# A change to a kernel

A Trainium2 kernel in Tile for eight cores. Each change is traced through the code before it is run; then its result is given, and at the end why.

## The inputs

From the reference program:

~~~python
D_MODEL = 1024
BATCH = 1
SEQ = 256
DEPTH = 1
DEC_BATCH = 1
DEC_SEQ = 512
PAST_LEN = 128
HEAD_DIM = 64
A_GROUPS = 4
A_WIDTH = A_GROUPS * HEAD_DIM
CHUNK = 128
B_HEADS = 4
B_WIDTH = B_HEADS * 2 * HEAD_DIM
C_HEADS = 4
C_WIDTH = C_HEADS * HEAD_DIM
MIX_WIDTH = A_WIDTH + B_WIDTH + C_WIDTH
IN_WIDTH = 2 * A_WIDTH + 3 * B_WIDTH + 3 * C_WIDTH
GRID_W = 64
NA_ROWS_MAX = 8
NA_COLS = 16
RPB_ROWS = 2 * NA_ROWS_MAX - 1
RPB_COLS = 2 * NA_COLS - 1
D_FF = ((8 * D_MODEL // 3 + 255) // 256) * 256
DEEPNORM_ALPHA = (2 * DEPTH) ** 0.25
DEEPNORM_BETA = (8 * DEPTH) ** -0.25
LN_EPS = 1e-5
Q_BLOCK = 128
kernel_name = 'hybrid_gmlp_diffattn_natten_encoder'
_first_inputs = setup_float32
_narrow_inputs = setup_float32
~~~

The reference program's inputs, by name, type and shape, before any split over the cores:

~~~text
x_prompt: bfloat16 [1, 256, 1024]
x_sample: bfloat16 [1, 512, 1024]
w_in: bfloat16 [1, 1024, 2816]
w_out: bfloat16 [1, 1024, 1024]
a_ln_g: bfloat16 [1, 256]
a_ln_b: bfloat16 [1, 256]
a_w_s: bfloat16 [1, 4, 128, 128]
a_b_s: bfloat16 [1, 4, 128]
b_lambda_q1: bfloat16 [1, 64]
b_lambda_k1: bfloat16 [1, 64]
b_lambda_q2: bfloat16 [1, 64]
b_lambda_k2: bfloat16 [1, 64]
b_subln_g: bfloat16 [1, 128]
c_rpb: bfloat16 [1, 4, 15, 31]
w_gate: bfloat16 [1, 1024, 2816]
w_up: bfloat16 [1, 1024, 2816]
w_down: bfloat16 [1, 2816, 1024]
ln_g: bfloat16 [1, 2, 1024]
ln_b: bfloat16 [1, 2, 1024]
~~~

## The kernel

This version passes the check below.

~~~python
import numpy as np
from concourse import mybir
import concourse.bass as bass
from concourse.libnrt import PhysicalAddress, get_dma_mask_from_physical, logical_to_physical_core_id
NARMS = 128
NCONST = 200
BF = mybir.dt.bfloat16
F32 = mybir.dt.float32
U32 = mybir.dt.uint32
I32 = mybir.dt.int32
NWARM = 5
ACT = mybir.ActivationFunctionType
ALU = mybir.AluOpType
HG = ("core_b", "hbm")
ALPHA = 2.0 ** 0.25
EPS = 1e-5
def input_shard_spec():
    return {
        "x_prompt": (None, "core_a", None),
        "x_sample": (None, "core_a", None),
        "w_gate": (None, None, HG),
        "w_up": (None, None, HG),
        "a_ln_g": (None, HG),
        "a_ln_b": (None, HG),
        "a_w_s": (None, HG, None, None),
        "a_b_s": (None, HG, None),
        "c_rpb": (None, HG, None, None),
    }
def const_table():
    p = np.arange(128)
    q = p % 64
    st = np.clip(q - 8, 0, 48)[:, None]
    k = np.arange(64)[None, :]
    tab = np.zeros((8, 128, NCONST), np.float32)
    tab[:, :, 0:64] = np.where((k >= st) & (k < st + 16), 0.0, -1e30)
    tab[:, :, 64:192] = 8.0 * np.eye(128)[::-1]
    for r in range(8):
        s, h = r // 4, r % 4
        f = -8.0 * 2.0 ** (-2.0 * (h + 1))
        tab[r, :, 192:197] = [-f, f, f * (2 * s - 1), 256 * f, 128 * f]
    return tab
def split_mask(src, dsts):
    free = 0xFFFF
    per = 16 // len(dsts)
    res = {}
    masks = [get_dma_mask_from_physical(src, d) for d in dsts]
    for i in sorted(range(len(dsts)), key=lambda i: bin(masks[i]).count("1")):
        mine = [e for e in range(16) if (masks[i] & free) >> e & 1][:per]
        m = sum(1 << e for e in mine)
        free &= ~m
        res[i] = m
    return [res[i] for i in range(len(dsts))]
def gather_masks(src, dst, n):
    m = get_dma_mask_from_physical(src, dst)
    es = [e for e in range(16) if m >> e & 1]
    return [sum(1 << e for e in es[i::n]) for i in range(n)]
def kernel(tc, ins, outs):
    nc = tc.nc
    pool_e = nc.gpsimd
    SYNC = mybir.DependencyInfo(mybir.DependencyClass.Sync, mybir.DependencyReason.DATA)
    NOSYNC = mybir.DependencyInfo(mybir.DependencyClass.NoSync, mybir.DependencyReason.DATA)
    class InOrder:
        def __init__(self, eng):
            self.eng, self.last = eng, None
        def __getattr__(self, name):
            fn = getattr(self.eng, name)
            def call(*a, **k):
                r = fn(*a, **k)
                ins = getattr(r, "ins", None)
                if ins is not None:
                    if self.last is not None:
                        tc.add_manual_dep(ins, self.last.name, NOSYNC)
                    self.last = ins
                return r
            return call
    sp, act, dve, pe = InOrder(nc.sync), InOrder(nc.scalar), InOrder(nc.vector), InOrder(nc.tensor)
    const_d = nc.inline_tensor(const_table())
    scr = nc.dram_tensor("rpb_scr", [3, 384], BF)
    with tc.sbuf_pool(name="sb", bufs=1) as pool, tc.psum_pool(name="pp", bufs=8) as pp:
        def T(shape, dt, name):
            return pool.tile(shape, dt, name=name, tag=name)
        def PS(dt=F32):
            return pp.tile([128, 512 if dt == F32 else 1024], dt, name="ps", tag="ps")
        x = T([128, 3, 1024], BF, "x")
        wi = T([128, 8, 704], BF, "wi")
        rrow = T([1, 3, 384], BF, "rrow")
        ws = T([128, 128], BF, "ws")
        brow = T([5, 128], BF, "brow")
        lrow = T([33, 128], BF, "lrow")
        gab = T([128, 2, 64], BF, "gab")
        cst = T([128, 192], F32, "cst")
        slo = T([128, 5], F32, "slo")
        trev = T([128, 3, 6, 64], BF, "trev")
        rp = ins["c_rpb"][0]
        xs_d = ins["x_sample"][0].rearrange("(a p) f -> p a f", p=128)
        warm = T([128, 512], BF, "warm")
        dve.memset(warm[:].bitcast(U32), 0)
        dve.memset(rrow[:].bitcast(U32), 0)
        dve.memset(brow[:], 0.0)
        i0 = T([128, 384], F32, "i0")
        pool_e.iota(i0[:], pattern=[[-1, 384]], base=128, channel_multiplier=1, allow_small_or_imprecise_dtypes=True)
        sp.dma_start(out=x[:, 0, :], in_=ins["x_prompt"][0])
        act.dma_start(out=x[:, 1, :], in_=xs_d[:, 0])
        act.dma_start(out=x[:, 2, :], in_=xs_d[:, 1])
        act.preload_act_table(ACT.Gelu_apprx_tanh)
        pid = nc.sync.partition_id()
        hh = pid % 4
        win = ins["w_in"][0].rearrange("(k p) f -> p k f", p=128)
        pida = nc.scalar.partition_id()
        ssa = pida // 4
        def wload(o, off, n):
            return sp.dma_start(out=wi[:, :, o:o + n], in_=win[:, :, bass.ds(hh * n + off, n)])
        CA, CKB, CQK, CV, CQB = 0, 128, 256, 384, 576
        wload(CKB, 1024, 128)
        wload(CQK, 2048, 64)
        act.dma_start(out=slo[:], in_=const_d[bass.ds(pida, 1), :, 192:197].rearrange("a p f -> (a p) f"))
        act.dma_start(out=rrow[:, 0, 64:64 + 217], in_=rp[0:1, 4:11, :].rearrange("a d c -> a (d c)"))
        act.dma_start(out=rrow[:, 1, 64:64 + 217].rearrange("a (d c) -> a d c", d=7), in_=rp[0:1, bass.ds((1 - ssa) * 8, 7), :])
        act.dma_start(out=rrow[:, 2, 64:64 + 93].rearrange("a (d c) -> a d c", d=3), in_=rp[0:1, bass.ds((2 - ssa) * 4, 3), :])
        wload(CQK + 64, 2304, 64)
        wload(CA, 0, 64)
        wload(CA + 64, 256, 64)
        wload(CQB, 512, 128)
        lam_names = ["b_lambda_q1", "b_lambda_k1", "b_lambda_q2", "b_lambda_k2"]
        for i, nm_ in enumerate(lam_names[:2]):
            sp.dma_start(out=brow[i:i + 1, 0:64], in_=ins[nm_][:])
        def late_loads():
            act.dma_start(out=scr[:].rearrange("w f -> (w f)").rearrange("(a f) -> a f", a=1), in_=rrow[:].rearrange("a w f -> a (w f)"))
        def later_loads(ev):
            d = wload(CV, 1536, 128)
            tc.add_manual_dep(d.ins, ev.ins.name, SYNC)
            wload(CV + 128, 2560, 64)
            for i, nm_ in enumerate(lam_names):
                if i > 1:
                    sp.dma_start(out=brow[i:i + 1, 0:64], in_=ins[nm_][:])
            sp.dma_start(out=brow[4:5, :], in_=ins["a_b_s"][0])
            sp.dma_start(out=cst[:], in_=const_d[bass.ds(pid, 1), :, 0:192].rearrange("a p f -> (a p) f"))
            for i, nm_ in enumerate(["a_ln_g", "a_ln_b"]):
                sp.dma_start(out=gab[:, i, :], in_=bass.AP(ins[nm_][:].tensor, offset=ins[nm_][:].offset, ap=[[0, 128], [1, 64]]))
            for w in range(3):
                for qb in range(2):
                    sp.dma_start(out=trev[64 * qb:64 * qb + 64, w], in_=bass.AP(scr[:].tensor, offset=w * 384 + 16 + 31 * qb, ap=[[1, 64], [31, 6], [1, 64]]))
            sp.dma_start(out=ws[:], in_=ins["a_w_s"][0, 0])
            sp.dma_start(out=lrow[32:33, :], in_=ins["b_subln_g"][:])
            sp.dma_start(out=lrow[0:16, :], in_=ins["ln_g"][0].rearrange("n (k p) -> (n k) p", p=128))
            sp.dma_start(out=lrow[16:32, :], in_=ins["ln_b"][0].rearrange("n (k p) -> (n k) p", p=128))
            load_bulk(13)
        wo = T([128, 2, 4, 1024], BF, "wo")
        wo_d = ins["w_out"][0]
        wgu = T([128, 8, 1408], BF, "wgu")
        wg_d = ins["w_gate"][0].rearrange("(k p) f -> p k f", p=128)
        wu_d = ins["w_up"][0].rearrange("(k p) f -> p k f", p=128)
        wd = T([128, 22, 1024], BF, "wd")
        wd_d = ins["w_down"][0].rearrange("(r f) d -> r f d", r=4)
        bulk = []
        for r in range(0, 4, 2):
            bulk.append((wo[0:64, 1, r:r + 2], wo_d[768 + 64 * r:896 + 64 * r].rearrange("(r p) d -> p r d", p=64)))
            bulk.append((wo[64:128, 1, r:r + 2], wo_d[64 * r:64 * r + 128].rearrange("(r p) d -> p r d", p=64)))
        for r in range(4):
            bulk.append((wo[:, 0, r], wo_d[256 + 128 * r:384 + 128 * r]))
        for k in range(8):
            bulk.append((wgu[:, k, 0:704], wg_d[:, k]))
        for k in range(8):
            bulk.append((wgu[:, k, 768:1408], wu_d[:, k, 0:640]))
            if k % 4 == 3:
                bulk.append((wgu[:, k - 3:k + 1, 704:768], wu_d[:, k - 3:k + 1, 640:704]))
        for m in range(5):
            for r in range(4):
                for c in range(2):
                    bulk.append((wd[:, 4 * m + r, 512 * c:512 * c + 512], wd_d[r, 128 * m:128 * m + 128, 512 * c:512 * c + 512]))
        for r in range(4):
            bulk.append((wd[64 * (r & 1):64 * (r & 1) + 64, 20 + r // 2, :], wd_d[r, 640:704, :]))
        def load_bulk(n, ev=None):
            for _ in range(n):
                o_, i_ = bulk.pop(0)
                d = sp.dma_start(out=o_, in_=i_)
                if ev is not None:
                    tc.add_manual_dep(d.ins, ev.ins.name, SYNC)
                    ev = None
        fin = T([128, 6, 1024], BF, "fin")
        pool_e.memset(fin[:].bitcast(U32), 0)
        kvp = T([128, 384], BF, "kBp")
        kcp = T([64, 384], BF, "kCp")
        vp = T([128, 3, 192], BF, "vp")
        stR = T([128, 4, 6], F32, "stR")
        mR = T([128, 2, 4, 96], BF, "mR")
        x1R = [T([128, 4, n, 96], BF, f"x1R{c}") for c, n in enumerate((2, 3, 3))]
        rsR = T([128, 4, 96], F32, "rsR")
        hR = [T([128, 4, 2, 96], BF, f"hR{i}") for i in range(2)]
        hR4 = T([128, 4, 96], BF, "hR4")
        hR5 = T([128, 2, 96], BF, "hR5")
        pidg = pool_e.partition_id()
        hg = pidg % 4
        pswarm = PS()
        for i in range(NWARM):
            pe.matmul(pswarm[:], lhsT=warm[:, 0:128], rhs=warm[:], start=True, stop=True)
        ident = T([128, 128], BF, "ident")
        dve.tensor_scalar(out=ident[:], in0=i0[:, 128:256], scalar1=0.0, scalar2=None, op0=ALU.is_equal)
        onesk = T([128, 128], BF, "onesk")
        dve.memset(onesk[:], 1.0 / 1024)
        ones1 = T([128, 128], BF, "ones1")
        dve.memset(ones1[:], 1.0 / 128)
        onesb = T([128, 128], BF, "onesb")
        dve.memset(onesb[:], 1.0)
        onesf = T([64, 128], F32, "onesf")
        dve.memset(onesf[:], 1.0)
        eps = T([128, 1], F32, "eps")
        dve.memset(eps[:], EPS)
        shared = [kvp[:], kcp[:], vp[:], stR[:], mR[:], x1R[0][:], x1R[1][:], x1R[2][:], rsR[:], hR[0][:], hR[1][:], hR4[:], hR5[:], fin[:]]
        with tc.collective(replica_groups=[list(range(8))], shared_outs=shared, sems=17) as cc:
            sk, skc, sv, sst, smc, smb, sx1a, sx1b, sx1c, srs, sh0, sh1, sh2, *sf = cc.sems
            def arms():
                for arm in tc.SwitchCoreId([mybir.EngineType.Pool], n=NARMS):
                    me = arm.logical % 8
                    base = arm.logical - me
                    yield me, [logical_to_physical_core_id(base + r, arm.node_id_4, trn_type="TRN2") for r in range(8)]
            def send(me, ph, lst, sem, masks=None):
                ms = masks or split_mask(ph[me], [ph[r] for r, _, _ in lst])
                tr = []
                for (r, dst, src), m in zip(lst, ms):
                    pa = PhysicalAddress.from_phys(ph[r])
                    tr.append(bass.RemoteDMATransfer(dma_engine_mask=m, srcs=[src], dsts=[bass.Dst(dst, rid=pa.rid, pnc=pa.pnc, write_sem=sem.sem)]))
                cc.remote_dma_fused(tr)
            xT = T([128, 8, 384], BF, "xT")
            for t in range(3):
                ps = PS(BF)
                for k in range(8):
                    pe.transpose(ps[:, k * 128:k * 128 + 128], x[:, t, k * 128:k * 128 + 128], ident[:])
                v = ps[:].rearrange("p (k n) -> p k n", k=8)
                dve.tensor_copy(out=xT[:, 0:4, t * 128:t * 128 + 128], in_=v[:, 0:4, :])
                act.copy(out=xT[:, 4:8, t * 128:t * 128 + 128], in_=v[:, 4:8, :])
            late_loads()
            ali = T([128, 1408], F32, "ali")
            dve.tensor_scalar(out=ali[:, 0:384], in0=i0[:], scalar1=slo[:, 0:1], scalar2=None, op0=ALU.mult)
            dve.tensor_scalar(out=ali[:, 384:768], in0=i0[:], scalar1=slo[:, 2:3], scalar2=slo[:, 3:4], op0=ALU.mult, op1=ALU.add)
            dve.scalar_tensor_tensor(out=ali[:, 0:384], in0=i0[:], scalar=slo[:, 1:2], in1=ali[:, 0:384], op0=ALU.mult, op1=ALU.min)
            dve.tensor_scalar(out=ali[:, 768:896], in0=i0[:, 128:256], scalar1=slo[:, 2:3], scalar2=slo[:, 4:5], op0=ALU.mult, op1=ALU.add)
            def proj(col, n=128):
                ps = PS()
                for k in range(8):
                    pe.matmul(ps[:n, 0:384], lhsT=wi[:, k, col:col + n], rhs=xT[:, k, :], start=k == 0, stop=k == 7)
                return ps
            kB = T([128, 384], BF, "kB")
            ps = proj(CKB)
            later_loads(dve.tensor_copy(out=kB[:], in_=ps[:, 0:384]))
            qC = T([64, 384], BF, "qC")
            kC = T([64, 384], BF, "kC")
            ps = proj(CQK)
            act.copy(out=kC[:], in_=ps[64:128, 0:384])
            dve.tensor_copy(out=qC[:], in_=ps[0:64, 0:384])
            xres = T([128, 8, 96], BF, "xres")
            pool_e.tensor_copy(out=xres[:], in_=xT[:, :, bass.ds(hg * 96, 96)])
            u = T([128, 3, 64], F32, "u")
            vg = T([128, 3, 64], F32, "vg")
            st = T([128, 6], F32, "st")
            junk = T([128, 64], F32, "junk")
            psA = PS()
            for t in range(3):
                for k in range(8):
                    pe.matmul(psA[:, t * 128:t * 128 + 128], lhsT=xT[:, k, t * 128:t * 128 + 128], rhs=wi[:, k, CA:CA + 128], start=k == 0, stop=k == 7)
            for t in range(3):
                act.activation(out=vg[:, t, :], in_=psA[:, t * 128 + 64:t * 128 + 128], func=ACT.Gelu_apprx_tanh, accum_out=st[:, t:t + 1])
                dve.tensor_tensor_reduce(out=junk[:], in0=vg[:, t, :], in1=vg[:, t, :], scale=1.0, scalar=0.0, op0=ALU.mult, op1=ALU.add, accum_out=st[:, 3 + t:4 + t])
            act.activation(out=u[:], in_=psA[:, 0:384].rearrange("p (t c) -> p t c", t=3)[:, :, 0:64], func=ACT.Gelu_apprx_tanh)
            for me, ph in arms():
                g = me & 4
                send(me, ph, [(me ^ 4, kvp[:], kB[:])], sk)
                send(me, ph, [(me ^ 4, kcp[:], kC[:])], skc)
                send(me, ph, [(g + r, stR[:, me & 3, :], st[:]) for r in range(4)], sst)
            cc.wait_inc(sk, 8, acquire=[kvp[:]])
            cc.wait_inc(skc, 8, acquire=[kcp[:]])
            cc.wait_inc(sst, 16, acquire=[stR[:]])
            act.preload_act_table(ACT.Exp)
            flip = T([128, 128], BF, "flip")
            pool_e.tensor_copy(out=flip[:], in_=cst[:, 64:192])
            maskb = T([128, 64], BF, "maskb")
            pool_e.tensor_copy(out=maskb[:], in_=cst[:, 0:64])
            zero = T([128, 1], F32, "zero")
            dve.memset(zero[:], 0.0)
            qB = T([128, 384], BF, "qB")
            ps = proj(CQB)
            dve.tensor_copy(out=qB[:], in_=ps[:, 0:384])
            vO = T([128, 3, 192], BF, "vO")
            psO = {}
            sb = [T([128, 512], F32, f"sb{i}") for i in range(3)]
            nsb = [0]
            pr = [T([128, 256 if i < 3 else 512], BF, f"pr{i}") for i in range(9)]
            aT = [T([128, 256 if i < 2 else 512], BF, f"aT{i}") for i in range(6)]
            dg = [T([128, 128], BF, f"dg{i}") for i in range(9)]
            nm = T([128, 9], F32, "nm")
            rs = T([128, 9], F32, "rs")
            rc = T([128, 9], F32, "rc")
            sq = T([128, 384], BF, "sq")
            mixB = T([128, 384], BF, "mixB")
            oB = T([128, 384], F32, "oB")
            mixCA = T([128, 384], BF, "mixCA")
            pss = {}
            def bias(t, a, off):
                if a == 0:
                    return t[:, 128:1408].rearrange("p (w c) -> p w c", c=640)[:, :, 0:128]
                return t[:, 0:768].rearrange("p (w c) -> p w c", w=2)[:, :, off:off + 256]
            def width(a):
                return 128 if a == 0 else 256
            def buf(a, j):
                return a * 3 + j
            def S(a, j):
                n = width(a)
                qs = slice(a * 128, a * 128 + 128)
                ks = slice(0, 128) if a == 0 else slice(128, 384)
                ps = pss[a, j] = PS()
                if j == 2:
                    lhs, own, peer = qC[:, qs], kC[:, ks], kcp[:, ks]
                else:
                    c = slice(64 * j, 64 * j + 64)
                    lhs, own, peer = qB[c, qs], kB[c, ks], kvp[c, ks]
                for w, keys in enumerate((own, peer)):
                    pe.matmul(ps[:, w * n:w * n + n], lhsT=lhs, rhs=keys, start=j < 2 or w == 0, stop=j < 2, skip_group_check=True)
                if j == 2:
                    for w in range(2):
                        e0 = 4 - 2 * a
                        tr = trev[:, w, e0:e0 + 4] if a else (trev[:, 0, 2:4], trev[:, 2, 0:2])[w]
                        pe.matmul(ps[:, w * n:w * n + n], lhsT=flip[:], rhs=tr.rearrange("p e c -> p (e c)"), start=False, stop=False, skip_group_check=True)
                    pe.matmul(ps[:, 0:2 * n].rearrange("p (e c) -> p e c", c=64), lhsT=ident[:], rhs=maskb[:].unsqueeze(1).to_broadcast([128, n // 32, 64]), start=False, stop=True, skip_group_check=True)
            def M(a, j):
                n, b, i = width(a), buf(a, j), a * 3 + j
                bi = zero[:].unsqueeze(1).to_broadcast([128, 2, n]) if j == 2 else bias(ali, a, (2 - a) * 128)
                ps = pss.pop((a, j))
                sb_ = sb[nsb[0] % 3]
                nsb[0] += 1
                dve.tensor_tensor_reduce(out=sb_[:, 0:2 * n].rearrange("p (w c) -> p w c", w=2), in0=ps[:, 0:2 * n].rearrange("p (w c) -> p w c", w=2), in1=bi, scale=-0.125, scalar=3e38, op0=ALU.add, op1=ALU.min, accum_out=nm[:, i:i + 1])
                act.activation(out=pr[b][:, 0:2 * n], in_=(ps if j == 2 else sb_)[:, 0:2 * n], func=ACT.Exp, bias=nm[:, i:i + 1], scale=0.125 if j == 2 else -1.0, accum_out=rs[:, i:i + 1])
            def D(a, *js):
                for j in js:
                    i = a * 3 + j
                    dve.reciprocal(out=rc[:, i:i + 1], in_=rs[:, i:i + 1])
                for j in js:
                    b, i = buf(a, j), a * 3 + j
                    if j == 1:
                        dve.tensor_scalar(out=dg[b][:], in0=ident[:], scalar1=rc[:, i:i + 1], scalar2=nlam[:], op0=ALU.mult, op1=ALU.mult)
                    else:
                        dve.tensor_scalar(out=dg[b][:], in0=ident[:], scalar1=rc[:, i:i + 1], scalar2=None, op0=ALU.mult)
            psT = {}
            def TB(a):
                n, b = width(a), buf(a, 0)
                t_ = psT["B", a] = PS()
                for kb in range(n // 64):
                    kc = slice(kb * 128, kb * 128 + 128)
                    pe.matmul(t_[:, kc], lhsT=pr[b][:, kc], rhs=dg[b][:], start=True, stop=False)
                    pe.matmul(t_[:, kc], lhsT=pr[b + 1][:, kc], rhs=dg[b + 1][:], start=False, stop=True)
            def TC(a):
                n, b = width(a), buf(a, 2)
                t_ = psT["C", a] = PS()
                for kb in range(n // 64):
                    kc = slice(kb * 128, kb * 128 + 128)
                    pe.matmul(t_[:, kc], lhsT=pr[b][:, kc], rhs=dg[b][:], start=True, stop=True)
            def E(g, a, copy):
                n = width(a)
                copy(out=aT[a * 2 + (g == "C")][:, 0:2 * n], in_=psT.pop((g, a))[:, 0:2 * n])
            def vtiles(a):
                return [vO[:, 0], vp[:, 0]] if a == 0 else [vO[:, 1], vO[:, 2], vp[:, 1], vp[:, 2]]
            def OB(a):
                qs = slice(a * 128, a * 128 + 128)
                b_ = "B" if a else "B0"
                if b_ not in psO:
                    psO[b_] = PS()
                vt = vtiles(a)
                for kb, v_ in enumerate(vt):
                    pe.matmul(psO[b_][:, qs], lhsT=v_[:, 0:128], rhs=aT[a * 2][:, kb * 128:kb * 128 + 128], start=kb == 0, stop=kb == len(vt) - 1)
            def SQ(c0, c1):
                qs = slice(128 * c0, 128 * c1)
                act.activation(out=sq[:, qs], in_=psO["B" if c0 else "B0"][:, qs], func=ACT.Square)
            def GB(c0, c1):
                qs = slice(128 * c0, 128 * c1)
                act.activation(out=oB[:, qs], in_=psO["B" if c0 else "B0"][:, qs], func=ACT.Copy, scale=g08[:])
            def RR(a):
                qs = slice(a * 128, a * 128 + 128)
                if "R" not in psO:
                    psO["R"] = PS()
                pe.matmul(psO["R"][:, a:a + 1], lhsT=sq[:, qs], rhs=ones1[:, 0:1], start=True, stop=True)
            def OC(a):
                qs = slice(a * 128, a * 128 + 128)
                if "C" not in psO:
                    psO["C"] = PS()
                vt = vtiles(a)
                for kb, v_ in enumerate(vt):
                    pe.matmul(psO["C"][0:64, qs], lhsT=v_[:, 128:192], rhs=aT[a * 2 + 1][:, kb * 128:kb * 128 + 128], start=kb == 0, stop=kb == len(vt) - 1)
            bcol = T([128, 5], F32, "bcol")
            wsT = T([128, 128], BF, "wsT")
            lp = T([64, 2], F32, "lp")
            el = T([128, 2], F32, "el")
            nlam = T([128, 1], F32, "nlam")
            psb = PS(BF)
            def V(t):
                ps = PS()
                for k in range(8):
                    pe.matmul(ps[:, 0:192], lhsT=xT[:, k, t * 128:t * 128 + 128], rhs=wi[:, k, CV:CV + 192], start=k == 0, stop=k == 7)
                act.copy(out=vO[:, t, :], in_=ps[:, 0:192])
            S(1, 0)
            S(1, 1)
            M(1, 0)
            S(2, 0)
            V(0)
            pe.transpose(psb[:, 0:5], brow[:], ident[0:5, 0:5])
            M(1, 1)
            dve.tensor_copy(out=bcol[:], in_=psb[:, 0:5])
            dve.tensor_tensor(out=lp[:], in0=bcol[0:64, 0:4:2], in1=bcol[0:64, 1:4:2], op=ALU.mult)
            S(2, 1)
            V(1)
            psl = PS()
            pe.matmul(psl[:, 0:2], lhsT=onesf[:], rhs=lp[:], start=True, stop=True)
            act.activation(out=el[:], in_=psl[:, 0:2], func=ACT.Exp)
            M(2, 0)
            V(2)
            tot = T([128, 6], F32, "tot")
            tA = T([128, 6], F32, "tA")
            pool_e.tensor_tensor(out=tot[:], in0=stR[:, 0], in1=stR[:, 1], op=ALU.add)
            pool_e.tensor_tensor(out=tA[:], in0=stR[:, 2], in1=stR[:, 3], op=ALU.add)
            pool_e.tensor_tensor(out=tot[:], in0=tot[:], in1=tA[:], op=ALU.add)
            pool_e.tensor_scalar(out=tot[:], in0=tot[:], scalar1=1.0 / 256, scalar2=None, op0=ALU.mult)
            msq = T([128, 3], F32, "msq")
            hv = T([128, 3], F32, "hv")
            pool_e.tensor_tensor(out=msq[:], in0=tot[:, 0:3], in1=tot[:, 0:3], op=ALU.mult)
            pool_e.tensor_tensor(out=msq[:], in0=tot[:, 3:6], in1=msq[:], op=ALU.subtract)
            pool_e.tensor_scalar(out=msq[:], in0=msq[:], scalar1=EPS, scalar2=None, op0=ALU.add)
            pool_e.tensor_scalar(out=hv[:], in0=msq[:], scalar1=-0.5, scalar2=None, op0=ALU.mult)
            rsA = T([128, 3], F32, "rsA")
            for me, ph in arms():
                send(me, ph, [(me ^ 4, vp[:], vO[:])], sv)
            cc.wait_inc(sv, 8, acquire=[vp[:]])
            dve.tensor_tensor(out=nlam[:], in0=el[:, 1:2], in1=el[:, 0:1], op=ALU.subtract)
            dve.tensor_scalar(out=nlam[:], in0=nlam[:], scalar1=-0.2, scalar2=None, op0=ALU.add)
            D(1, 0, 1)
            M(2, 1)
            S(0, 0)
            S(0, 1)
            TB(1)
            M(0, 0)
            E("B", 1, act.copy)
            M(0, 1)
            S(1, 2)
            D(2, 0, 1)
            dve.tensor_scalar(out=rsA[:].bitcast(I32), in0=msq[:].bitcast(I32), scalar1=-0.5, scalar2=1597463007.0, op0=ALU.mult, op1=ALU.add)
            for it in range(2):
                pool_e.tensor_tensor(out=tA[:, 0:3], in0=rsA[:], in1=rsA[:], op=ALU.mult)
                pool_e.tensor_tensor(out=tA[:, 0:3], in0=tA[:, 0:3], in1=hv[:], op=ALU.mult)
                pool_e.tensor_scalar(out=tA[:, 0:3], in0=tA[:, 0:3], scalar1=1.5, scalar2=None, op0=ALU.add)
                pool_e.tensor_tensor(out=rsA[:], in0=tA[:, 0:3], in1=rsA[:], op=ALU.mult)
            for t in range(3):
                pool_e.tensor_scalar(out=vg[:, t, :], in0=vg[:, t, :], scalar1=tot[:, t:t + 1], scalar2=rsA[:, t:t + 1], op0=ALU.subtract, op1=ALU.mult)
            vln = T([128, 3, 64], BF, "vln")
            pool_e.tensor_tensor(out=vg[:], in0=vg[:], in1=gab[:, 0:1, :].to_broadcast([128, 3, 64]), op=ALU.mult)
            pool_e.tensor_tensor(out=vln[:], in0=vg[:], in1=gab[:, 1:2, :].to_broadcast([128, 3, 64]), op=ALU.add)
            M(1, 2)
            TB(2)
            D(0, 0, 1)
            S(2, 2)
            E("B", 2, act.copy)
            TB(0)
            M(2, 2)
            pe.transpose(psb[:, 128:256], ws[:], ident[:])
            S(0, 2)
            cols = T([128, 33], F32, "cols")
            psc = PS(BF)
            pe.transpose(psc[:, 0:33], lrow[:], ident[0:33, 0:33])
            g08 = T([128, 1], F32, "g08")
            E("B", 0, dve.tensor_copy)
            OB(1)
            OB(2)
            dve.tensor_copy(out=cols[:], in_=psc[:, 0:33])
            dve.tensor_scalar(out=g08[:], in0=cols[:, 32:33], scalar1=0.8, scalar2=None, op0=ALU.mult)
            dve.tensor_copy(out=wsT[:], in_=psb[:, 128:256])
            SQ(1, 3)
            D(1, 2)
            M(0, 2)
            OB(0)
            TC(1)
            SQ(0, 1)
            act.preload_act_table(ACT.Sqrt)
            D(2, 2)
            E("C", 1, dve.tensor_copy)
            TC(2)
            D(0, 2)
            E("C", 2, dve.tensor_copy)
            OC(1)
            TC(0)
            psA = PS()
            pe.matmul(psA[:, 0:192], lhsT=wsT[:], rhs=vln[:].rearrange("p t c -> p (t c)"), start=True, stop=True)
            for a in range(3):
                RR(a)
            E("C", 0, dve.tensor_copy)
            OC(2)
            rsB = T([128, 3], F32, "rsB")
            rsq = T([128, 3], F32, "rsq")
            act.activation(out=rsB[:], in_=psO["R"][:, 0:3], func=ACT.Sqrt, bias=eps[:])
            GB(1, 3)
            GB(0, 1)
            aO = T([128, 3, 64], BF, "aO")
            dve.scalar_tensor_tensor(out=aO[:].rearrange("p t c -> p (t c)"), in0=psA[:, 0:192], scalar=bcol[:, 4:5], in1=u[:].rearrange("p t c -> p (t c)"), op0=ALU.add, op1=ALU.mult)
            OC(0)
            psa = PS(BF)
            for t in range(3):
                pe.transpose(psa[0:64, t * 128:t * 128 + 128], aO[:, t, :], ident[:])
            dve.reciprocal(out=rsq[:], in_=rsB[:])
            act.copy(out=mixCA[0:64, :], in_=psO["C"][0:64, 0:384])
            psB = PS()
            dr = T([128, 3, 128], BF, "dr")
            for t in range(3):
                dve.tensor_scalar(out=dr[:, t], in0=ident[:], scalar1=rsq[:, t:t + 1], scalar2=None, op0=ALU.mult)
            act.copy(out=mixCA[64:128, :], in_=psa[0:64, 0:384])
            for t in range(3):
                pe.matmul(psB[:, t * 128:t * 128 + 128], lhsT=onesb[:], rhs=dr[:, t], start=True, stop=True)
            ev = dve.tensor_tensor(out=mixB[:], in0=oB[:], in1=psB[:, 0:384], op=ALU.mult)
            mixes = ((1, mixCA, smc), (0, mixB, smb))
            for me, ph in arms():
                g = me & 4
                for i, buf_, sem_ in mixes:
                    send(me, ph, [(g + r, mR[:, i, me & 3, :], buf_[:, r * 96:r * 96 + 96]) for r in range(4)], sem_)
            for i, buf_, sem_ in mixes:
                cc.wait_inc(sem_, 16, acquire=[mR[:, i]])
            gtab = T([128, 8, 96], BF, "gtab")
            act.copy(out=gtab[:], in_=cols[:, 0:8].unsqueeze(2).to_broadcast([128, 8, 96]))
            btab = T([128, 8, 96], BF, "btab")
            act.copy(out=btab[:], in_=cols[:, 16:24].unsqueeze(2).to_broadcast([128, 8, 96]))
            pswarm = PS()
            for i in range(4):
                pe.matmul(pswarm[:], lhsT=warm[:, 0:128], rhs=warm[:], start=True, stop=True)
            load_bulk(13, ev)
            z = T([128, 8, 96], BF, "z")
            zq = T([128, 8, 96], BF, "zq")
            mean = T([128, 96], F32, "mean")
            m2 = T([128, 96], F32, "m2")
            rstd = T([128, 96], BF, "rstd")
            def resid_stats(pss, res, stats):
                for b in range(2):
                    for c in range(2):
                        k0 = 4 * b + 2 * c
                        zb = z[:, k0:k0 + 2].rearrange("p k n -> p (k n)")
                        dve.scalar_tensor_tensor(out=zb, in0=res[:, k0:k0 + 2].rearrange("p k n -> p (k n)"), scalar=ALPHA, in1=pss[k0 // 2][:, 0:192], op0=ALU.mult, op1=ALU.add)
                        stats(k0, z)
                        act.activation(out=zq[:, k0:k0 + 2].rearrange("p k n -> p (k n)"), in_=zb, func=ACT.Square)
                        stats(k0, zq)
            pss = [PS() for _ in range(4)]
            for idx in (1, 0):
                for p in range(4):
                    for r in range(4):
                        for m in range(2):
                            pe.matmul(pss[p][:, m * 96:m * 96 + 96], lhsT=wo[:, idx, r, (2 * p + m) * 128:(2 * p + m) * 128 + 128], rhs=mR[:, idx, r, :], start=idx == 1 and r == 0 and m == 0, stop=idx == 0 and r == 3, skip_group_check=True)
            x1 = T([128, 8, 96], BF, "x1")
            dgx = T([128, 8, 96], BF, "dgx")
            rs1 = T([128, 96], F32, "rs1")
            ps = PS()
            def stats1(k0, t_):
                c = 0 if t_ is z else 96
                for k in (k0, k0 + 1):
                    pe.matmul(ps[:, c:c + 96], lhsT=onesk[:], rhs=t_[:, k], start=k == 0 and c == 0, stop=k == 7, skip_group_check=True)
            resid_stats(pss, xres, stats1)
            std = T([128, 96], BF, "std")
            bst = T([128, 3, 96], BF, "bst")
            pswarm = PS()
            for i in range(14):
                pe.matmul(pswarm[:], lhsT=warm[:, 0:128], rhs=warm[:], start=True, stop=True)
            dve.tensor_copy(out=mean[:], in_=ps[:, 0:96])
            meanb = T([128, 96], BF, "meanb")
            act.copy(out=meanb[:], in_=mean[:])
            dve.tensor_tensor(out=m2[:], in0=mean[:], in1=mean[:], op=ALU.mult)
            dve.tensor_tensor(out=m2[:], in0=ps[:, 96:192], in1=m2[:], op=ALU.subtract)
            act.activation(out=std[:], in_=m2[:], func=ACT.Sqrt, bias=eps[:])
            act.activation(out=m2[:], in_=m2[:], func=ACT.Sqrt, bias=eps[:])
            act.preload_act_table(ACT.Silu)
            pieces = ((0, 2, sx1a), (2, 5, sx1b), (5, 8, sx1c))
            for k0, k1, _ in pieces:
                n, zc, dc = k1 - k0, z[:, k0:k1], dgx[:, k0:k1]
                dve.tensor_tensor(out=dc, in0=zc, in1=meanb[:].unsqueeze(1).to_broadcast([128, n, 96]), op=ALU.subtract)
                dve.tensor_tensor(out=dc, in0=dc, in1=gtab[:, k0:k1], op=ALU.mult)
                dve.tensor_tensor(out=bst[:, 0:n], in0=std[:].unsqueeze(1).to_broadcast([128, n, 96]), in1=btab[:, k0:k1], op=ALU.mult)
                ev = dve.tensor_tensor(out=dc, in0=dc, in1=bst[:, 0:n], op=ALU.add)
            dve.reciprocal(out=rs1[:], in_=m2[:])
            for me, ph in arms():
                g = me & 4
                for c, (k0, k1, sem_) in enumerate(pieces):
                    send(me, ph, [(g + r, x1R[c][:, me & 3], dgx[:, k0:k1]) for r in range(4)], sem_)
                send(me, ph, [(g + r, rsR[:, me & 3], rs1[:]) for r in range(4)], srs)
            for c, (k0, k1, sem_) in enumerate(pieces):
                cc.wait_inc(sem_, 16, acquire=[x1R[c][:]])
            cc.wait_inc(srs, 16, acquire=[rsR[:]])
            load_bulk(len(bulk), ev)
            for o_, nm_, n_ in ((x[0:96, 1, :], "ln_b", 96), (x[0:1, 2, :], "ln_g", 1)):
                src = ins[nm_][0, 1:2]
                sp.dma_start(out=o_, in_=bass.AP(src.tensor, offset=src.offset, ap=[[0, n_], [1, 1024]]))
            pool_e.tensor_tensor(out=x1[:], in0=dgx[:], in1=rs1[:].unsqueeze(1).to_broadcast([128, 8, 96]), op=ALU.mult)
            for k in range(8):
                pool_e.tensor_scalar(out=x[:, 0, k * 128:k * 128 + 128], in0=ident[:], scalar1=cols[:, 8 + k:9 + k], scalar2=None, op0=ALU.mult)
            hB = [T([128, 4, 2, 96], BF, f"hB{i}") for i in range(2)]
            h4 = T([128, 4, 96], BF, "h4")
            h5 = T([64, 4, 96], BF, "h5")
            sg = [T([128, 384], BF, f"sg{i}") for i in range(2)]
            def up(col, ps=None, ks=range(8)):
                ps = ps or PS()
                for k in ks:
                    pe.matmul(ps[:, 0:384].rearrange("p (s n) -> p s n", s=4), lhsT=wgu[:, k, col:col + 128], rhs=x1R[(k > 1) + (k > 4)][:, :, k - (0, 2, 5)[(k > 1) + (k > 4)], :], start=k == 0, stop=k == 7)
                return ps
            first = {c: PS() for c in (0, 768, 128, 896)}
            for ks in (range(2), range(2, 5)):
                for c in first:
                    up(c, first[c], ks)
            tu = [T([128, 384], BF, f"tu{i}") for i in range(2)]
            rsF = rsR[:].rearrange("p s n -> p (s n)")
            for m in range(6):
                s_, g_, u_ = sg[m % 2], sb[m % 2][:, 0:384], tu[m % 2]
                if m < 5:
                    pg, pu = [up(c, first.get(c), range(5 if c in first else 0, 8)) for c in (128 * m, 768 + 128 * m)]
                    dve.tensor_tensor(out=g_, in0=pg[:, 0:384], in1=rsF, op=ALU.mult)
                    act.activation(out=s_[:], in_=g_, func=ACT.Silu)
                    dst = hB[m // 2][:, :, m % 2, :] if m < 4 else h4[:]
                    dve.tensor_tensor(out=u_[:], in0=pu[:, 0:384], in1=rsF, op=ALU.mult)
                    dve.tensor_tensor(out=dst, in0=u_[:].rearrange("p (s n) -> p s n", s=4), in1=s_[:].rearrange("p (s n) -> p s n", s=4), op=ALU.mult)
                else:
                    pg = up(640)
                    dve.tensor_tensor(out=g_[0:64, :], in0=pg[0:64, 0:384], in1=rsF[0:64], op=ALU.mult)
                    act.activation(out=s_[0:64, :], in_=g_[0:64, :], func=ACT.Silu)
                    dve.tensor_tensor(out=u_[0:64, :], in0=pg[64:128, 0:384], in1=rsF[0:64], op=ALU.mult)
                    dve.tensor_tensor(out=h5[:], in0=u_[0:64, :].rearrange("p (s n) -> p s n", s=4), in1=s_[0:64, :].rearrange("p (s n) -> p s n", s=4), op=ALU.mult)
                if m in (1, 3):
                    b = m // 2
                    for me, ph in arms():
                        g = me & 4
                        send(me, ph, [(g + r, hR[b][:, me & 3], hB[b][:, r]) for r in range(4)], (sh0, sh1)[b])
                    cc.wait_inc((sh0, sh1)[b], 16, acquire=[hR[b][:]])
            for me, ph in arms():
                g = me & 4
                q = me & 3
                ms = split_mask(ph[me], [ph[g + r] for r in range(4)])
                send(me, ph, [(g + r, hR4[:, q, :], h4[:, r]) for r in range(4)], sh2, ms)
                send(me, ph, [(g + r, hR5[64 * (q & 1):64 * (q & 1) + 64, q // 2, :], h5[:, r]) for r in range(4)], sh2, ms)
            cc.wait_inc(sh2, 32, acquire=[hR4[:], hR5[:]])
            act.preload_act_table(ACT.Sqrt)
            pss = [PS() for _ in range(4)]
            order = [(hR[m // 2][:, r, m % 2, :], 4 * m + r) for m in range(4) for r in range(4)]
            order += [(hR4[:, r, :], 16 + r) for r in range(4)] + [(hR5[:, q, :], 20 + q) for q in range(2)]
            for part in (order[:16], order[16:]):
                for p in range(4):
                    for rhs, kt in part:
                        for m in range(2):
                            pe.matmul(pss[p][:, m * 96:m * 96 + 96], lhsT=wd[:, kt, (2 * p + m) * 128:(2 * p + m) * 128 + 128], rhs=rhs, start=kt == 0 and m == 0, stop=kt == 21, skip_group_check=True)
            psM, psY = PS(), [PS(), PS()]
            def stats2(k0, t_):
                c = 0 if t_ is z else 1
                for k in (k0, k0 + 1):
                    pe.matmul(psM[0:96, c:c + 1], lhsT=t_[:, k], rhs=onesk[:, 0:1], start=k == 0 and c == 0, stop=k == 7, skip_group_check=True)
                    if c == 0:
                        pe.matmul(psR[:, 0:96], lhsT=onesk[:], rhs=z[:, k], start=k == 0, stop=k == 7)
                for k in (k0, k0 + 1) if c == 0 else ():
                    pe.matmul(psY[k // 4][0:96, k % 4 * 128:k % 4 * 128 + 128], lhsT=z[:, k], rhs=x[:, 0, k * 128:k * 128 + 128], start=k % 4 == 0, stop=False, skip_group_check=True)
            psR = PS()
            resid_stats(pss, x1, stats2)
            nmr = T([1, 96], BF, "nmr")
            mc = T([96, 1], F32, "mc")
            sd = T([96, 1], F32, "sd")
            act.activation(out=nmr[:], in_=psR[0:1, 0:96], func=ACT.Copy, scale=-1.0)
            dve.tensor_scalar(out=mc[:], in0=psM[0:96, 0:1], scalar1=psM[0:96, 0:1], scalar2=None, op0=ALU.mult)
            dve.tensor_tensor(out=sd[:], in0=psM[0:96, 1:2], in1=mc[:], op=ALU.subtract)
            act.activation(out=sd[:], in_=sd[:], func=ACT.Sqrt, bias=eps[0:96])
            for c in range(2):
                pe.matmul(psY[c][0:96, :], lhsT=nmr[:], rhs=x[0:1, 2, 512 * c:512 * c + 512], start=False, stop=True, skip_group_check=True)
            dve.reciprocal(out=sd[:], in_=sd[:])
            y = T([96, 1024], BF, "y")
            for c in range(4):
                cs = slice(256 * c, 256 * c + 256)
                dve.scalar_tensor_tensor(out=y[:, cs], in0=psY[c // 2][0:96, 256 * (c % 2):256 * (c % 2) + 256], scalar=sd[:], in1=x[0:96, 1, cs], op0=ALU.mult, op1=ALU.add)
            for me, ph in arms():
                h, s_ = me & 3, me >> 2
                runs = {0: [(0, 96, 0, 0)], 1: [(0, 32, 0, 96), (32, 64, 1, 0)], 2: [(0, 64, 1, 64), (64, 32, 2, 0)], 3: [(0, 96, 2, 32)]}[h]
                for c in range(4):
                    cs = slice(256 * c, 256 * c + 256)
                    lst = []
                    for y0, n, t, p0 in runs:
                        t_ = s_ if t == 0 else 1 + 2 * s_ + t
                        lst.append((0, fin[p0:p0 + n, t_, cs], y[y0:y0 + n, cs]))
                    send(me, ph, lst, sf[c], gather_masks(ph[me], ph[0], len(lst)))
                if me == 0:
                    for c in range(4):
                        cc.wait_inc(sf[c], 4 * 16 + 4 * 8, acquire=[fin[:, :, 256 * c:256 * c + 256]])
        for c in range(4):
            cs = slice(256 * c, 256 * c + 256)
            sp.dma_start(out=outs[0][0, :, cs].rearrange("(t p) f -> p t f", p=128), in_=fin[:, 0:2, cs])
            act.dma_start(out=outs[1][0, :, cs].rearrange("(t p) f -> p t f", p=128), in_=fin[:, 2:6, cs])
~~~

## The check

Each version is built for the chip and then run in the instruction-level simulator with its race detector on. The run must end, and the outputs must be finite and agree with the reference within bounds. A version can fail by a data race, a semaphore race, a deadlock, NaN or inf, wrong values, a read of memory that it has not written, or a refusal by the build. The simulator fills memory that was never written with NaN and refuses most reads of bytes that still belong to an earlier tile. Tile gives a tile its slot at its first write; tiles of one tag take their slots in the order in which the code first writes them, while other ready work may be reordered; a deadlock over slots is found when the kernel is built.

## Change 1, to the kernel above

~~~diff
--- before.py
+++ after.py
@@ -112,15 +112,15 @@
             return sp.dma_start(out=wi[:, :, o:o + n], in_=win[:, :, bass.ds(hh * n + off, n)])
         CA, CKB, CQK, CV, CQB = 0, 128, 256, 384, 576
         wload(CKB, 1024, 128)
-        wload(CQK, 2048, 64)
+        wload(CQB, 512, 128)
         act.dma_start(out=slo[:], in_=const_d[bass.ds(pida, 1), :, 192:197].rearrange("a p f -> (a p) f"))
         act.dma_start(out=rrow[:, 0, 64:64 + 217], in_=rp[0:1, 4:11, :].rearrange("a d c -> a (d c)"))
         act.dma_start(out=rrow[:, 1, 64:64 + 217].rearrange("a (d c) -> a d c", d=7), in_=rp[0:1, bass.ds((1 - ssa) * 8, 7), :])
         act.dma_start(out=rrow[:, 2, 64:64 + 93].rearrange("a (d c) -> a d c", d=3), in_=rp[0:1, bass.ds((2 - ssa) * 4, 3), :])
-        wload(CQK + 64, 2304, 64)
         wload(CA, 0, 64)
         wload(CA + 64, 256, 64)
-        wload(CQB, 512, 128)
+        wload(CQK, 2048, 64)
+        wload(CQK + 64, 2304, 64)
         lam_names = ["b_lambda_q1", "b_lambda_k1", "b_lambda_q2", "b_lambda_k2"]
         for i, nm_ in enumerate(lam_names[:2]):
             sp.dma_start(out=brow[i:i + 1, 0:64], in_=ins[nm_][:])
@@ -243,13 +243,11 @@
             kB = T([128, 384], BF, "kB")
             ps = proj(CKB)
             later_loads(dve.tensor_copy(out=kB[:], in_=ps[:, 0:384]))
-            qC = T([64, 384], BF, "qC")
-            kC = T([64, 384], BF, "kC")
-            ps = proj(CQK)
-            act.copy(out=kC[:], in_=ps[64:128, 0:384])
-            dve.tensor_copy(out=qC[:], in_=ps[0:64, 0:384])
             xres = T([128, 8, 96], BF, "xres")
             pool_e.tensor_copy(out=xres[:], in_=xT[:, :, bass.ds(hg * 96, 96)])
+            qB = T([128, 384], BF, "qB")
+            ps = proj(CQB)
+            dve.tensor_copy(out=qB[:], in_=ps[:, 0:384])
             u = T([128, 3, 64], F32, "u")
             vg = T([128, 3, 64], F32, "vg")
             st = T([128, 6], F32, "st")
@@ -262,25 +260,12 @@
                 act.activation(out=vg[:, t, :], in_=psA[:, t * 128 + 64:t * 128 + 128], func=ACT.Gelu_apprx_tanh, accum_out=st[:, t:t + 1])
                 dve.tensor_tensor_reduce(out=junk[:], in0=vg[:, t, :], in1=vg[:, t, :], scale=1.0, scalar=0.0, op0=ALU.mult, op1=ALU.add, accum_out=st[:, 3 + t:4 + t])
             act.activation(out=u[:], in_=psA[:, 0:384].rearrange("p (t c) -> p t c", t=3)[:, :, 0:64], func=ACT.Gelu_apprx_tanh)
-            for me, ph in arms():
-                g = me & 4
-                send(me, ph, [(me ^ 4, kvp[:], kB[:])], sk)
-                send(me, ph, [(me ^ 4, kcp[:], kC[:])], skc)
-                send(me, ph, [(g + r, stR[:, me & 3, :], st[:]) for r in range(4)], sst)
-            cc.wait_inc(sk, 8, acquire=[kvp[:]])
-            cc.wait_inc(skc, 8, acquire=[kcp[:]])
-            cc.wait_inc(sst, 16, acquire=[stR[:]])
             act.preload_act_table(ACT.Exp)
-            flip = T([128, 128], BF, "flip")
-            pool_e.tensor_copy(out=flip[:], in_=cst[:, 64:192])
-            maskb = T([128, 64], BF, "maskb")
-            pool_e.tensor_copy(out=maskb[:], in_=cst[:, 0:64])
             zero = T([128, 1], F32, "zero")
             dve.memset(zero[:], 0.0)
-            qB = T([128, 384], BF, "qB")
-            ps = proj(CQB)
-            dve.tensor_copy(out=qB[:], in_=ps[:, 0:384])
             vO = T([128, 3, 192], BF, "vO")
+            qC = T([64, 384], BF, "qC")
+            kC = T([64, 384], BF, "kC")
             psO = {}
             sb = [T([128, 512], F32, f"sb{i}") for i in range(3)]
             nsb = [0]
@@ -398,19 +383,22 @@
             S(1, 0)
             S(1, 1)
             M(1, 0)
-            S(2, 0)
-            V(0)
-            pe.transpose(psb[:, 0:5], brow[:], ident[0:5, 0:5])
+            ps = proj(CQK)
             M(1, 1)
-            dve.tensor_copy(out=bcol[:], in_=psb[:, 0:5])
-            dve.tensor_tensor(out=lp[:], in0=bcol[0:64, 0:4:2], in1=bcol[0:64, 1:4:2], op=ALU.mult)
-            S(2, 1)
-            V(1)
-            psl = PS()
-            pe.matmul(psl[:, 0:2], lhsT=onesf[:], rhs=lp[:], start=True, stop=True)
-            act.activation(out=el[:], in_=psl[:, 0:2], func=ACT.Exp)
-            M(2, 0)
-            V(2)
+            act.copy(out=kC[:], in_=ps[64:128, 0:384])
+            dve.tensor_copy(out=qC[:], in_=ps[0:64, 0:384])
+            for me, ph in arms():
+                g = me & 4
+                send(me, ph, [(me ^ 4, kvp[:], kB[:])], sk)
+                send(me, ph, [(g + r, stR[:, me & 3, :], st[:]) for r in range(4)], sst)
+                send(me, ph, [(me ^ 4, kcp[:], kC[:])], skc)
+            cc.wait_inc(sk, 8, acquire=[kvp[:]])
+            cc.wait_inc(skc, 8, acquire=[kcp[:]])
+            cc.wait_inc(sst, 16, acquire=[stR[:]])
+            flip = T([128, 128], BF, "flip")
+            pool_e.tensor_copy(out=flip[:], in_=cst[:, 64:192])
+            maskb = T([128, 64], BF, "maskb")
+            pool_e.tensor_copy(out=maskb[:], in_=cst[:, 0:64])
             tot = T([128, 6], F32, "tot")
             tA = T([128, 6], F32, "tA")
             pool_e.tensor_tensor(out=tot[:], in0=stR[:, 0], in1=stR[:, 1], op=ALU.add)
@@ -424,6 +412,18 @@
             pool_e.tensor_scalar(out=msq[:], in0=msq[:], scalar1=EPS, scalar2=None, op0=ALU.add)
             pool_e.tensor_scalar(out=hv[:], in0=msq[:], scalar1=-0.5, scalar2=None, op0=ALU.mult)
             rsA = T([128, 3], F32, "rsA")
+            S(2, 0)
+            V(0)
+            pe.transpose(psb[:, 0:5], brow[:], ident[0:5, 0:5])
+            dve.tensor_copy(out=bcol[:], in_=psb[:, 0:5])
+            dve.tensor_tensor(out=lp[:], in0=bcol[0:64, 0:4:2], in1=bcol[0:64, 1:4:2], op=ALU.mult)
+            S(2, 1)
+            V(1)
+            psl = PS()
+            pe.matmul(psl[:, 0:2], lhsT=onesf[:], rhs=lp[:], start=True, stop=True)
+            act.activation(out=el[:], in_=psl[:, 0:2], func=ACT.Exp)
+            M(2, 0)
+            V(2)
             for me, ph in arms():
                 send(me, ph, [(me ^ 4, vp[:], vO[:])], sv)
             cc.wait_inc(sv, 8, acquire=[vp[:]])
@@ -431,14 +431,6 @@
             dve.tensor_scalar(out=nlam[:], in0=nlam[:], scalar1=-0.2, scalar2=None, op0=ALU.add)
             D(1, 0, 1)
             M(2, 1)
-            S(0, 0)
-            S(0, 1)
-            TB(1)
-            M(0, 0)
-            E("B", 1, act.copy)
-            M(0, 1)
-            S(1, 2)
-            D(2, 0, 1)
             dve.tensor_scalar(out=rsA[:].bitcast(I32), in0=msq[:].bitcast(I32), scalar1=-0.5, scalar2=1597463007.0, op0=ALU.mult, op1=ALU.add)
             for it in range(2):
                 pool_e.tensor_tensor(out=tA[:, 0:3], in0=rsA[:], in1=rsA[:], op=ALU.mult)
@@ -450,6 +442,14 @@
             vln = T([128, 3, 64], BF, "vln")
             pool_e.tensor_tensor(out=vg[:], in0=vg[:], in1=gab[:, 0:1, :].to_broadcast([128, 3, 64]), op=ALU.mult)
             pool_e.tensor_tensor(out=vln[:], in0=vg[:], in1=gab[:, 1:2, :].to_broadcast([128, 3, 64]), op=ALU.add)
+            S(0, 0)
+            S(0, 1)
+            TB(1)
+            M(0, 0)
+            E("B", 1, act.copy)
+            M(0, 1)
+            S(1, 2)
+            D(2, 0, 1)
             M(1, 2)
             TB(2)
             D(0, 0, 1)
@@ -530,40 +530,44 @@
             mean = T([128, 96], F32, "mean")
             m2 = T([128, 96], F32, "m2")
             rstd = T([128, 96], BF, "rstd")
-            def resid_stats(pss, res, stats):
-                for b in range(2):
-                    for c in range(2):
-                        k0 = 4 * b + 2 * c
-                        zb = z[:, k0:k0 + 2].rearrange("p k n -> p (k n)")
-                        dve.scalar_tensor_tensor(out=zb, in0=res[:, k0:k0 + 2].rearrange("p k n -> p (k n)"), scalar=ALPHA, in1=pss[k0 // 2][:, 0:192], op0=ALU.mult, op1=ALU.add)
-                        stats(k0, z)
-                        act.activation(out=zq[:, k0:k0 + 2].rearrange("p k n -> p (k n)"), in_=zb, func=ACT.Square)
-                        stats(k0, zq)
+            def resid(p, pss, res):
+                k0 = 2 * p
+                zb = z[:, k0:k0 + 2].rearrange("p k n -> p (k n)")
+                dve.scalar_tensor_tensor(out=zb, in0=res[:, k0:k0 + 2].rearrange("p k n -> p (k n)"), scalar=ALPHA, in1=pss[p][:, 0:192], op0=ALU.mult, op1=ALU.add)
+                act.activation(out=zq[:, k0:k0 + 2].rearrange("p k n -> p (k n)"), in_=zb, func=ACT.Square)
             pss = [PS() for _ in range(4)]
+            ps, psm = PS(), PS()
+            def stats1(k0, t_):
+                d_ = psm if t_ is z else ps
+                for k in (k0, k0 + 1):
+                    pe.matmul(d_[:, 0:96], lhsT=onesk[:], rhs=t_[:, k], start=k == 0, stop=k == 7)
             for idx in (1, 0):
                 for p in range(4):
                     for r in range(4):
                         for m in range(2):
                             pe.matmul(pss[p][:, m * 96:m * 96 + 96], lhsT=wo[:, idx, r, (2 * p + m) * 128:(2 * p + m) * 128 + 128], rhs=mR[:, idx, r, :], start=idx == 1 and r == 0 and m == 0, stop=idx == 0 and r == 3, skip_group_check=True)
+                    if idx == 0:
+                        resid(p, pss, xres)
+                        if p > 0:
+                            stats1(2 * p - 2, z)
+                        if p > 1:
+                            stats1(2 * p - 4, zq)
+            stats1(6, z)
+            stats1(4, zq)
+            stats1(6, zq)
             x1 = T([128, 8, 96], BF, "x1")
             dgx = T([128, 8, 96], BF, "dgx")
             rs1 = T([128, 96], F32, "rs1")
-            ps = PS()
-            def stats1(k0, t_):
-                c = 0 if t_ is z else 96
-                for k in (k0, k0 + 1):
-                    pe.matmul(ps[:, c:c + 96], lhsT=onesk[:], rhs=t_[:, k], start=k == 0 and c == 0, stop=k == 7, skip_group_check=True)
-            resid_stats(pss, xres, stats1)
             std = T([128, 96], BF, "std")
             bst = T([128, 3, 96], BF, "bst")
             pswarm = PS()
             for i in range(14):
                 pe.matmul(pswarm[:], lhsT=warm[:, 0:128], rhs=warm[:], start=True, stop=True)
-            dve.tensor_copy(out=mean[:], in_=ps[:, 0:96])
+            dve.tensor_copy(out=mean[:], in_=psm[:, 0:96])
             meanb = T([128, 96], BF, "meanb")
             act.copy(out=meanb[:], in_=mean[:])
             dve.tensor_tensor(out=m2[:], in0=mean[:], in1=mean[:], op=ALU.mult)
-            dve.tensor_tensor(out=m2[:], in0=ps[:, 96:192], in1=m2[:], op=ALU.subtract)
+            dve.tensor_tensor(out=m2[:], in0=ps[:, 0:96], in1=m2[:], op=ALU.subtract)
             act.activation(out=std[:], in_=m2[:], func=ACT.Sqrt, bias=eps[:])
             act.activation(out=m2[:], in_=m2[:], func=ACT.Sqrt, bias=eps[:])
             act.preload_act_table(ACT.Silu)
@@ -637,11 +641,7 @@
             pss = [PS() for _ in range(4)]
             order = [(hR[m // 2][:, r, m % 2, :], 4 * m + r) for m in range(4) for r in range(4)]
             order += [(hR4[:, r, :], 16 + r) for r in range(4)] + [(hR5[:, q, :], 20 + q) for q in range(2)]
-            for part in (order[:16], order[16:]):
-                for p in range(4):
-                    for rhs, kt in part:
-                        for m in range(2):
-                            pe.matmul(pss[p][:, m * 96:m * 96 + 96], lhsT=wd[:, kt, (2 * p + m) * 128:(2 * p + m) * 128 + 128], rhs=rhs, start=kt == 0 and m == 0, stop=kt == 21, skip_group_check=True)
+            psR = PS()
             psM, psY = PS(), [PS(), PS()]
             def stats2(k0, t_):
                 c = 0 if t_ is z else 1
@@ -651,8 +651,20 @@
                         pe.matmul(psR[:, 0:96], lhsT=onesk[:], rhs=z[:, k], start=k == 0, stop=k == 7)
                 for k in (k0, k0 + 1) if c == 0 else ():
                     pe.matmul(psY[k // 4][0:96, k % 4 * 128:k % 4 * 128 + 128], lhsT=z[:, k], rhs=x[:, 0, k * 128:k * 128 + 128], start=k % 4 == 0, stop=False, skip_group_check=True)
-            psR = PS()
-            resid_stats(pss, x1, stats2)
+            for part in (order[:16], order[16:]):
+                for p in range(4):
+                    for rhs, kt in part:
+                        for m in range(2):
+                            pe.matmul(pss[p][:, m * 96:m * 96 + 96], lhsT=wd[:, kt, (2 * p + m) * 128:(2 * p + m) * 128 + 128], rhs=rhs, start=kt == 0 and m == 0, stop=kt == 21, skip_group_check=True)
+                    if kt == 21:
+                        resid(p, pss, x1)
+                        if p > 0:
+                            stats2(2 * p - 2, z)
+                        if p > 1:
+                            stats2(2 * p - 4, zq)
+            stats2(6, z)
+            stats2(4, zq)
+            stats2(6, zq)
             nmr = T([1, 96], BF, "nmr")
             mc = T([96, 1], F32, "mc")
             sd = T([96, 1], F32, "sd")
~~~

### Trace

1. Hunks in order.
 - Loads: `wload(CQB, 512, 128)` moves to second; the two CQK loads move behind the CA loads. Columns of `wi` are unchanged.
 - The early `proj(CQK)`, `qC` and `kC` go; `qB` and `proj(CQB)` come in their place (tag "ps").
 - The first `arms()` block with `sk`, `skc`, `sst`, its three `wait_inc` lines, `flip` and `maskb` leave this place. `qC` and `kC` are only declared here.
 - After `S(1, 0)`, `S(1, 1)`, `M(1, 0)`: `proj(CQK)`, `M(1, 1)`, the copies to `kC` and `qC`, then sends, waits, `flip`, `maskb` and the `tot` chain, then `S(2, 0)`, `V(0)` and the rest.
 - `S(0, 0)` to `D(2, 0, 1)` move behind the `rsA`/`vln` instructions.
 - `resid_stats` becomes `resid(p, pss, res)`; `stats1` uses two banks, `psm` and `ps`.
 - The second layer norm interleaves `resid` and `stats2` with the down projection; `psR` is created earlier.

2. Loads. The new order on `sp` writes `wi[:, :, 128:256]`, `576:704`, `0:64`, `64:128`, `256:320`, `320:384`; later V fills `384:576`. These are the same disjoint columns, 704 in all. `proj(CQB)` reads 576:704, written by the moved load before it in code order. The engine's read of a loaded tile gets its semaphore from Tile, so no order between DMAs is needed. Nothing is lost here.

3. Moved `qB`. `ps = proj(CQB)` fills 128 partitions by 384 fp32 columns, 1536 bytes of one bank, and `dve.tensor_copy(out=qB[:], in_=ps[:, 0:384])` reads it. `S` reads `qB` afterwards. The name is bound before `S(1, 0)` is called. Closed.

4. The removed block carried three waits: `cc.wait_inc(sk, 8, acquire=[kvp[:]])`, `skc` for `kcp`, and `sst` for `stR`. Which readers now stand before their new place? For a=1, j=0, `S` takes `c = slice(0, 64)` and `ks = slice(128, 384)`, and binds `lhs, own, peer = qB[c, qs], kB[c, ks], kvp[c, ks]`. The loop `for w, keys in enumerate((own, peer))` issues w=0 with `kB` into columns 0:256 and w=1 with `kvp[0:64, 128:384]` into columns 256:512. `S(1, 1)` does the same with `kvp[64:128, 128:384]`.

5. Who writes those bytes before? `kvp = T([128, 384], BF, "kBp")` has no memset; only `fin` among the shared tiles gets `pool_e.memset`. Its sole content comes from `send(me, ph, [(me ^ 4, kvp[:], kB[:])], sk)` on the partner core, and the sole local fence is the `sk` wait. In the changed code the sequence is `S(1, 0)`, `S(1, 1)`, `M(1, 0)`, `proj(CQK)`, `M(1, 1)`, two copies, sends, then `cc.wait_inc(sk, 8, acquire=[kvp[:]])`. So the two peer matmuls come before the acquire in the traced order.

6. Could Tile still order them? Its dependencies come from each tile's access history, so a reader traced before the acquire can only make the acquire wait for the reader, which is the wrong direction. No other semaphore connects the partner's DMA to this PE. PE also is chained by `InOrder`: `S(1, 0)`, `S(1, 1)`, then `proj(CQK)`.

7. Could the data happen to be there? `kC` comes from `act.copy(out=kC[:], in_=ps[64:128, 0:384])` after `M(1, 1)`'s activation on the in-order `act`, and that needs `S(1, 1)`. The `kvp` send itself needs only `kB`, but it shares one arm with the `kC` send. If the arm's waits sit ahead of the branch, no core sends before its `S(1, 1)` has run, so each pair of cores reads unwritten bytes. If the waits sit at each send, the remote write can overlap the read. The printed lines do not show which. Either way nothing makes the read come after the landing; with both cores symmetric, the early read is the likelier one.

8. What follows from the early read: the bytes are NaN fill, columns 256:512 of `pss[1, 0]` become NaN, and `M(1, 0)` reads them through `tensor_tensor_reduce` and `Exp`. The later remote write to the same bytes is also unordered with that read.

9. Other waits. `kcp` is read only in `S(a, 2)`, first in `S(1, 2)`, behind the `skc` wait. `stR` is read by the `tot` adds, which now follow the `sst` wait. `vp` is read by `OB` and `OC`, after `sv`. Counts agree: the pair sends expect 8 as before and `sst` 16. `cst` for `flip` is loaded by `later_loads`. These places are sound.

10. PSUM slots around attention. `pss[1, 0]`, `pss[1, 1]` and `proj(CQK)` hold three of eight; `psb` is created early but takes its slot at `pe.transpose(psb[:, 0:5], ...)`, after `S(2, 0)` and `V(0)`. `psb` lives until `wsT`, the score and V tiles are drained soon after. No cycle shows.

11. First layer norm. Is `stats1` right in two banks? `stats1(0, z)` runs at p=1 with `start=k == 0` into `psm`; `stats1(0, zq)` at p=2 into `ps`; the last is `stats1(6, zq)` with k=7 stop. Each bank holds one group, so the bits cleared by `start` harm no other sum. `resid(p)` reads bank p only once its idx=0 matmuls are done. Six banks plus `pswarm` make seven. `m2` now takes `ps[:, 0:96]`, matching.

12. Second layer norm. `kt` after the inner loop is 15 for `order[:16]` and 21 for the rest, so `resid` runs four times. `psM` gets its only start at k=0, c=0 in `stats2(0, z)`, before any `zq` matmul; column 1 then finds clear bits and overwrites, which the Trainium skill's PSUM page gives as a valid idiom. `psR` has its own bank; each `psY` starts at k=0 or 4. Four `pss`, `psR`, `psM` and two `psY` make eight, as before.

13. Weighing. The fault is the read of `kvp` ahead of its acquire, present in every schedule. It may be named as a race with the partner's write, or as NaN at the score reduction, but the earliest event is the matmul's read of bytes nothing has written. Forecast: failure by a read of never-written memory, with race and NaN as the nearest alternatives.

Verdict before the run: it reads memory that it has not written, or goes out of bounds (chance of passing: 4 in 100).

### Result

The version read memory that it had not written, or went out of bounds.

~~~text
concourse.bass_interp.WorkerFailure: Worker process crashed during simulation: 1 (exit code 1), 2 (exit code 1), 3 (exit code 1), 4 (exit code 1), 5 (exit code 1), 6 (exit code 1), 7 (exit code 1), 8 (exit code 1)
Worker 1 raised RuntimeError: Attempt to read data for sbuf tensor kBp_142 (id: 22) accessed memory that's uninitialized
(The other workers' errors are in this exception's `raised`, and on stderr.)
~~~

## Trying a fix

Steps 4, 5 and 13 found this fault: `kBp_142` is `kvp`, named "kBp", and the uninitialized read reported by Worker 1 is the peer matmul of `S(1, 0)`, traced ahead of the `sk` wait. The send of `kB` and that wait must come before it.

~~~diff
--- before.py
+++ after.py
@@ -261,4 +261,7 @@
                 dve.tensor_tensor_reduce(out=junk[:], in0=vg[:, t, :], in1=vg[:, t, :], scale=1.0, scalar=0.0, op0=ALU.mult, op1=ALU.add, accum_out=st[:, 3 + t:4 + t])
             act.activation(out=u[:], in_=psA[:, 0:384].rearrange("p (t c) -> p t c", t=3)[:, :, 0:64], func=ACT.Gelu_apprx_tanh)
+            for me, ph in arms():
+                send(me, ph, [(me ^ 4, kvp[:], kB[:])], sk)
+            cc.wait_inc(sk, 8, acquire=[kvp[:]])
             act.preload_act_table(ACT.Exp)
             zero = T([128, 1], F32, "zero")
@@ -390,8 +393,6 @@
             for me, ph in arms():
                 g = me & 4
-                send(me, ph, [(me ^ 4, kvp[:], kB[:])], sk)
                 send(me, ph, [(g + r, stR[:, me & 3, :], st[:]) for r in range(4)], sst)
                 send(me, ph, [(me ^ 4, kcp[:], kC[:])], skc)
-            cc.wait_inc(sk, 8, acquire=[kvp[:]])
             cc.wait_inc(skc, 8, acquire=[kcp[:]])
             cc.wait_inc(sst, 16, acquire=[stR[:]])
~~~

Every `S` that reads `kvp` now follows its acquire, and the early send needs only `kB`, so the two cores cannot wait on each other. `sk` still gains 8; `skc` and `sst` keep their counts and places. No tile is added. The remaining risks are the extra switch on Pool and a second fault, hidden so far, in the reordered attention or the interleaved layer norms; steps 9 to 12 found none, so a pass is likely. Chance of passing: 87 in 100.

The patched version passed the check.

The pass confirms that the early send and acquire suffice in the simulator; the patched version was not run on a chip. It cures the fault: every `S` follows the acquire. It gives up one shared arm for one more switch on Pool. Right after the copy to `kB` is another possible place. "the peer matmul of `S(1, 0)`" is likely, not shown: the message names no instruction, and `S(1, 1)` also read `kvp` early.

## Why change 1 failed

The deciding rule is the tools' settled semantics: by default `wait_inc` executes nothing, and of this core's reads and writes of `kvp` only those that come later in the code wait for the count. Before change 1 the send and the wait both stood ahead of `S(1, 0)`.

A chip could be harmed too: the Trainium skill's architecture page says engines synchronize only through semaphores, so the matmuls could use stale bytes. Not run.

The trace in hindsight. Steps 4 and 5 decided it.

Step 6 is loose in "can only make the acquire wait for the reader": `wait_inc` itself executes nothing; the early reads are not held for its count. The conclusion that nothing orders them stands.

Step 7 left open where the arm's waits sit. The first result settles that a read met unwritten bytes, not which placement holds. Step 8's NaN in the scores was not met, because the read itself was refused.

The patched version keeps both layer-norm rewrites, so the conclusions of steps 11 and 12 hold in the simulator.

To carry over. When a collective's send and `wait_inc` move later in a kernel, or the readers move earlier, list every read of the arriving data in each buffer in `acquire=` and check that it still comes after the wait in code order, helper functions that read a peer's half included.
